# A change to a kernel

A Trainium2 kernel in raw Bass. Each change is traced through the code before it is run; then its result is given, and at the end why.

## The inputs

From the reference program:

~~~python
D_MODEL = 1024
BATCH = 1
SEQ = 256
DEPTH = 1
GRID_W = 64
CTX_LEN = 256
NA_HEADS = 8
NA_HEAD_DIM = 64
NA_WIDTH = NA_HEADS * NA_HEAD_DIM
NA_KH = 8
NA_KW = 16
DN_HEADS = 8
DN_DK = 64
DN_DV = 64
DN_QK_W = DN_HEADS * DN_DK
DN_WIDTH = DN_HEADS * DN_DV
DN_CONV_W = 2 * DN_QK_W + DN_WIDTH
DN_CHUNK = 64
CONV_K = 3
ROPE_BASE = 10000.0
EPS = 1e-6
PROJ_WIDTH = 4 * NA_WIDTH + DN_CONV_W + DN_WIDTH + 4 * DN_HEADS + 2 * D_MODEL
DEPTH_2 = 2
CHUNK = 64
SGU_GROUPS = 4
SGU_GROUP_DIM = 64
SGU_WIDTH = SGU_GROUPS * SGU_GROUP_DIM
SGU_BLOCK = 128
RET_HEADS = 4
RET_KDIM = 64
RET_VDIM = 64
POOL_WINDOWS = (2, 4, 8, 16)
POOL_GROUP_DIM = 64
POOL_WIDTH = 4 * POOL_GROUP_DIM
MLA_HEADS = 4
MLA_Q_RANK = 256
MLA_KV_RANK = 128
MLA_NOPE_DIM = 64
MLA_ROPE_DIM = 32
MLA_V_DIM = 64
Q_BLOCK = 128
N_BRANCH = 4
BRANCH_WIDTH = 256
D_FF = 2816
PLE_DIM = 256
ALPHA = (2 * DEPTH_2) ** 0.25
BETA = (8 * DEPTH_2) ** -0.25
LN_EPS = 1e-5
RMS_EPS = 1e-6
GN_EPS = 1e-5
IN_COLS = sum(IN_SIZES)
def setup_inputs(seed=0):
    out = dict(first_inputs(seed))
    for name, value in second_inputs(seed + 1).items():
        if name != "x":
            out[name + "_2"] = value
    return out
def setup_inputs(seed=0):
    import zlib
    import numpy as np
    out = dict(_drawn_inputs(seed))
    spreads = {}
    factors = {'ctx': 4.095,
     'mod_b': 8.0,
     'norm_w': 8.0,
     'na_q_norm': 8.0,
     'na_k_norm': 8.0,
     'na_rpb': 8.0,
     'dn_A_log': 2.939,
     'dn_norm_w': 8.0,
     'sgu_ln_g_2': 8.0,
     'sgu_ln_b_2': 8.0,
     'sgu_b_2': 3.332,
     'pool_scale_2': 5.162,
     'mla_q_norm_2': 8.0,
     'mla_kv_norm_2': 8.0}
    for name, (base, spread) in spreads.items():
        noise = np.random.default_rng([zlib.crc32(name.encode()), seed]).standard_normal(out[name].shape)
        drawn = base * np.exp(spread * noise) if base else spread * noise
        out[name] = jnp.asarray(drawn.astype(out[name].dtype))
    for name, factor in factors.items():
        out[name] = (out[name] * factor).astype(out[name].dtype)
    return out
~~~

## The kernel

This version passes the check below. Parts that the changes do not touch are left out, as marked.

~~~python
import concourse.bass as bass
from concourse import mybir
from contextlib import ExitStack
import numpy as np
P = 128
T = 256
D = 1024
KD = D // P
LAYERS = 2
FF = 2816
FK = FF // P
FB = FF // 256
H1, HD = 8, 64
RING = 4
SLOT = 4 * 512
# ... lines 16 to 24 left out
for _name, _width in [("level_f", 2 * P), ("level_b", 2 * P), ("block", 8), ("unit", 64), ("na_mask", 64), ("cos", 2 * 32), ("sin", 2 * 32)]:
# ... lines 26 to 60 left out
def build(nc, stream, const, const_2, par1, par2, ln_params, rpb_bands, x_in, ctx_in, positions, out):
# ... lines 62 to 68 left out
    with ctx:
        def sb(name, cols, dt=f32):
            return ctx.enter_context(nc.sbuf_tensor(name, [P, cols], dt))
        sems = {}
        def S(name):
            if name not in sems:
                sems[name] = ctx.enter_context(nc.semaphore(name))
            return sems[name]
# ... lines 77 to 110 left out
        def K(name, a=0, b=None):
            at, width = CONST[name] if name in CONST else CONST_2[name]
            return cst[:, at + a:at + (width if b is None else b)]
# ... lines 114 to 116 left out
        ident = K("ident")
# ... lines 118 to 137 left out
        U = [Z, Z + 8192]
        gm = [carve(u, 8, P) for u in U]
        Bm = [carve(u + 1024, 8, P) for u in U]
        Xi = [carve(u + 2048, 8, P) for u in U]
        Xt = [carve(u + 3072, 8, P) for u in U]
# ... lines 143 to 149 left out
        Lt = [[ring[:, s % RING * SLOT + 1024 * d:s % RING * SLOT + 1024 * d + 1024]
# ... lines 151 to 158 left out
        Xp = spare(1600, 256)
        xtmp = spare(1856, 256)
        Xc = [spare(2112 + 128 * d, 128).rearrange("p (h c) -> p h c", c=16) for d in range(2)]
# ... lines 162 to 195 left out
        on = tiny(2, 8)
# ... lines 197 to 265 left out
        def changing(x, d, lev):
            v = x.rearrange("p h (g x s) -> p h g x s", x=2, s=2 ** lev)
# ... lines 268 to 277 left out
        def moved(eng, name):
            b, use = groups[name]
            eng.wait_ge(empty[b], use + 1)
        def summed(eng, name):
            b, use = groups[name]
            eng.wait_ge(full[b], use + 1)
# ... lines 284 to 292 left out
        block = ctx.enter_context(nc.Block())
        @block.tensor
        def _(pe):
# ... lines 296 to 311 left out
            def owe(ins, sem=None):
                if sem is not None:
                    ins.then_inc(sem, 1)
                elif state["owed"]:
# ... lines 316 to 412 left out
                for t in range(4):
                    tr(o[:, t * P:(t + 1) * P], cact[:, c % 2, t * P:(t + 1) * P], sem if t == 3 else None)
            for blk in range(3):
                w, done = chunks(KD, keep=True)
                for j in range(4):
                    c = blk * 4 + j
                    o, sem = open_bank(("dn", c))
                    for k in range(KD):
                        if c == 0:
                            moved(pe, ("xnT", k))
                        mm(o, w(k)[:, j * P:(j + 1) * P], hT[:, k, :], k == 0, k == KD - 1,
                           sem if k == KD - 1 else None)
                    if c >= 1:
                        dn_transpose(c - 1)
                done()
            w, done = chunks(KD, 32)
            o, sem = open_bank("ba")
            for t in range(4):
                for k in range(KD):
                    mm(o[:, t * 32:(t + 1) * 32], hT[:, k, t * P:(t + 1) * P], w(k), k == 0, k == KD - 1,
                       sem if t == 3 and k == KD - 1 else None)
            done("ba")
            dn_transpose(11)
            split_gemm("naq", hT_hi, hT_lo, [0, 1], KD)
            split_gemm("nak", hT_hi, hT_lo, [0, 1, 2, 3], KD)
            split_gemm("nav", hT_hi, hT_lo, [0, 1, 2, 3], KD)
            split_gemm("naz", hT_hi, hT_lo, [0, 1], KD)
            split_gemm("dnz", hT_hi, hT_lo, [0, 1], KD)
            for b in range(4):
                split_gemm(f"g1_{b}", hT_hi, hT_lo, [0, 1], KD)
            pe.wait_ge(S("qk_ready"), 1)
            for t in range(4):
                o, sem = open_bank(("dkT", t))
                for p in range(4):
                    tr(o[:, p * P:(p + 1) * P], dntok[:, t, 512 + p * P:512 + (p + 1) * P], sem if p == 3 else None)
            for t in range(2):
                o, sem = open_bank(("dqT", t))
                for p in range(4):
                    tr(o[:, p * P:(p + 1) * P], dntok[:, t, p * P:(p + 1) * P], sem if p == 3 else None)
            pe.wait_ge(S("g_ready"), 1)
            o, sem = open_bank("gc")
            gc = o[:, 0:192].rearrange("p (t n) -> p t n", n=48)
            for n, (m, d) in enumerate([("upper_incl", 0), ("lower_incl", 1), ("lower", 0), ("upper", 1),
                                        ("ones", 0), ("ones", 1)]):
                mm(gc[:, :, n * 8:n * 8 + 8], K(m), lg[:, :, d * 8:d * 8 + 8], sem=sem if n == 5 else None)
            def two(name, n, d, body, parity=False):
                for half in range(2):
                    o, sem = open_bank((name, n, d, half))
                    for i in range(4):
                        body(2 * i + half if parity else 4 * half + i, o[:, i * P:(i + 1) * P], sem if i == 3 else None)
            def decays(n):
                for d in range(2):
                    u = 2 * n + d
                    pe.wait_ge(S("gm"), u + 1)
                    incl = K("upper_incl") if d == 0 else K("lower_incl")
                    two("Et", n, d, lambda h, o, sem: mm(o, gm[d][:, h, :], incl, sem=sem))
                    pe.wait_ge(S("kb"), u + 1)
                    o, sem = open_bank(("kbT", n, d))
                    for p in range(4):
                        tr(o[:, p * P:(p + 1) * P], kb[d][:, p * P:(p + 1) * P], sem if p == 3 else None)
            def key_products(n):
                for d in range(2):
                    t = ORDER[d][n]
                    moved(pe, ("kbT", n, d))
                    def kk(h, o, sem):
                        r = slice(64 * (h % 2), 64 * (h % 2) + 64)
                        mm(o, dkT[r, h // 2, t * P:(t + 1) * P], kbT[d][r, h // 2, :], sem=sem)
# ... lines 480 to 486 stand in the diff
                    else:
                        moved(pe, ("Z4", n, d))
                    o, sem = open_bank((f"Y{lev}", n, d))
                    for h in range(8):
                        mm(o[:, h * 64:(h + 1) * 64].rearrange("p (g s) -> p g s", s=2 ** lev), Bm[d][:, h, :],
                           changing(Xi[d], d, lev)[:, h, :, :], sem=sem if h == 7 else None)
                for d in range(2):
                    moved(pe, (f"Y{lev}", n, d))
                    if lev == 5:
                        moved(pe, ("XT4", n, d, 0))
                        moved(pe, ("XT4", n, d, 1))
                    o, sem = open_bank((f"Z{lev}", n, d))
                    for h in range(8):
                        mm(o[:, h * 64:(h + 1) * 64], Xt[d][:, h, :], Yl[d][:, h * 64:(h + 1) * 64],
                           sem=sem if h == 7 else None)
                for d in range(2):
                    moved(pe, (f"Z{lev}", n, d))
                    two(f"XT{lev}", n, d, lambda h, o, sem: tr(o, Xi[d][:, h, :], sem))
            def last_level(n):
                for d in range(2):
                    a, c = early[d], late[d]
                    moved(pe, ("Z5", n, d))
                    o, sem = open_bank(("Y6", n, d))
                    for h in range(8):
                        mm(o[c, h * 64:(h + 1) * 64], Lt[n % 2][d][a, h, c], Xi[d][a, h, a], sem=sem if h == 7 else None)
                for d in range(2):
                    a, c = early[d], late[d]
                    moved(pe, ("Y6", n, d))
                    moved(pe, ("XT5", n, d, 0))
                    moved(pe, ("XT5", n, d, 1))
                    o, sem = open_bank(("Z6", n, d))
                    for h in range(8):
                        mm(o[a, h * 64:(h + 1) * 64], Yl[d][c, h * 64:(h + 1) * 64], Xt[d][c, h, c],
                           sem=sem if h == 7 else None)
            def state_products(n):
                for d in range(2):
                    t = ORDER[d][n]
                    if n:
                        moved(pe, ("SU", n - 1, d))
                        o, sem = open_bank(("KS", n, d))
                        for p in range(4):
                            mm(o[:, p * P:(p + 1) * P], dkT[:, p, t * P:(t + 1) * P], sblk[:, d, p, :],
                               sem=sem if p == 3 else None)
                if n == 2:
                    moved(pe, ("dqT", 0))
                    moved(pe, ("dqT", 1))
                for d in range(2):
                    t = ORDER[d][n]
                    if t < 2:
                        o, sem = open_bank(("QS", n, d))
                        for p in range(4):
                            mm(o[:, p * P:(p + 1) * P], dqT[:, p, t * P:(t + 1) * P], sblk[:, d, p, :],
                               sem=sem if p == 3 else None)
                for d in range(2):
                    t = ORDER[d][n]
                    if t < 2:
                        def kq(h, o, sem):
                            r = slice(64 * (h % 2), 64 * (h % 2) + 64)
                            mm(o, dkT[r, h // 2, t * P:(t + 1) * P], dqT[r, h // 2, t * P:(t + 1) * P], sem=sem)
                        two("KQ", n, d, kq, True)
            for t in range(4):
                moved(pe, ("dkT", t))
            decays(0)
            key_products(0)
            for n in range(4):
                for d in range(2):
                    pe.wait_ge(S("X16"), 2 * n + d + 1)
                    two("X1", n, d, lambda h, o, sem: tr(o, (Xi if d else Xt)[d][:, h, :], sem))
# ... lines 555 to 572 left out
                for d in range(2):
                    pe.wait_ge(S("R"), 2 * n + d + 1)
                    moved(pe, ("Z6", n, d))
                    o, sem = open_bank(("VN", n, d))
                    for h in range(8):
                        mm(o[:, h * 64:(h + 1) * 64], Xt[d][:, h, :], Rr[d][:, h * 64:(h + 1) * 64],
                           sem=sem if h == 7 else None)
                for d in range(2):
                    t = ORDER[d][n]
                    moved(pe, ("VN", n, d))
# ... lines 583 to 632 left out
            def merged_features(half):
                to_features("m1T", lambda t, k: m1[:, t, k * P:(k + 1) * P], "m1", None, (2 * half, 2 * half + 1))
# ... lines 635 to 640 left out
            for i in range(16):
                if i == 2:
                    pe.wait_ge(S("gdiag"), 2)
                    for half in range(2):
                        o, sem = open_bank(("gbc", half))
                        mm(o, K("ones"), m1[:, half, 0:512], sem=sem)
# ... lines 647 to 661 left out
            for half in range(2):
                for q in range(2):
                    moved(pe, ("m1T", 2 * half + q))
                for cb in range(2):
                    w, done = chunks(4)
                    for k in range(4):
                        for t, (o, sem) in enumerate(outs[cb]):
                            mm(o, m1T[:, 4 * half + k, t * P:(t + 1) * P], w(k), half == 0 and k == 0,
                               half == 1 and k == 3, sem if half == 1 and k == 3 else None)
                    done((f"wo1_{cb}", 1) if half else None)
                    if half == 0 and cb == 0:
# ... lines 673 to 694 left out
            for L in range(LAYERS):
# ... lines 696 to 722 left out
                for q in range(2):
                    o, sem = open_bank((f"pl{L}", q))
                    for i in range(2):
                        g = 2 * q + i
                        pm = K("pool_mean", g * 384, (g + 1) * 384)
# ... lines 728 to 826 left out
                x_features(2)
                for cb in range(2):
                    split_gemm((f"pg{L}", cb), xT_hi, xT_lo, [0, 1], KD, pairs=None if cb else f"xT{L}2")
                pe.wait_ge(S(f"pT_lo{L}"), 1)
                source = split_chunks()
                for cb in range(2):
                    split_gemm((f"pp{L}", cb), pT_hi, pT_lo, [0, 1], 2, 512, source, 2 * cb)
                source[1](((f"pp{L}", 1), 1))
                ffn(L, 2)
            assert state["slot"] == SLOTS_1 + LAYERS * SLOTS_L, state
            for t, s in enumerate(BIAS_SLOTS):
                slot_free[s] = S("nmx"), 8 * t + 8
        @block.sync
        def _(sp):
            sp.dma_start(pr1[:, :], par1).then_inc(S("par_first_in"), 16)
            for s in range(SLOTS_1 + LAYERS * SLOTS_L):
                if s >= RING:
                    freed(sp, s - RING)
                if s in LT_SLOTS:
                    for d in range(2):
                        summed(sp, ("Y6", 3, d))
                if s in BIAS_SLOTS:
                    t = BIAS_SLOTS.index(s)
                    for r in range(2):
                        row = 2 * t + r
                        sp.dma_start(bias[t][64 * r:64 * r + 64, :, :], rpb_bands[:, :, (3 - row) * 64:(7 - row) * 64])\
                          .then_inc(S("bias_in"), 16)
                    continue
                sp.dma_start(ring[:, (s % RING) * SLOT:(s % RING + 1) * SLOT],
                             stream[s - len([x for x in BIAS_SLOTS if x < s]), :, :])\
                  .then_inc(S(f"slot{s % RING}_loaded"), 16)
        @block.gpsimd
        def _(pool):
            pool.dma_start(xtok, x_in.rearrange("(t p) f -> p t f", p=P)).then_inc(S("x_in"), 16)
            pool.dma_start(ctxtok, ctx_in.rearrange("(t p) f -> p t f", p=P)).then_inc(S("ctx_in"), 16)
            pool.dma_start(cst[:, 0:CONST_FIRST], const).then_inc(S("const_in"), 16)
            pool.dma_start(pos_i[:, :], positions).then_inc(S("pos_in"), 16)
            parted = [0]
            def part(upto):
                while parted[0] < min(upto, SPLIT_1):
                    j = parted[0]
                    s = SPLIT_SLOTS[j] % RING
                    for i in range(2):
                        pool.wait_ge(S("w_hi_done"), 2 * j + i + 1)
                        at = i * SLOT // 2, (i + 1) * SLOT // 2
                        hi, lo = parts(j)
                        nc.gpsimd.tensor_tensor(lo[:, at[0]:at[1]], ring[:, s * SLOT + at[0]:s * SLOT + at[1]],
                                                hi[:, at[0]:at[1]].bitcast(f32), ALU.subtract)\
                            .then_inc(S("w_lo_first"), 1)
                    parted[0] += 1
            part(SPLIT_1)
            pool.wait_ge(S("const_in"), 16)
            mul = lambda o, a, b: nc.gpsimd.tensor_tensor(o, a, b, ALU.mult)
            pool.wait_ge(S("g_ready"), 1)
            pool.wait_ge(S("qk_ready"), 1)
            pool.wait_ge(S("beta"), 1)
            summed(pool, ("g1_3", 1))
            def keys(t):
                return dntok[:, t, 512:1024].rearrange("p (h e) -> p h e", e=64)
            def scaled(n):
                for d in range(2):
                    t = ORDER[d][n]
                    if n:
                        for half in range(2):
                            summed(pool, ("Et", n - 1, d, half))
                        summed(pool, ("kbT", n - 1, d))
                    mask = K("lower") if d == 0 else K("upper")
                    mul(gm[d][:, :, :], lg[:, t, d * 8:d * 8 + 8].unsqueeze(2).to_broadcast([P, 8, P]),
# ... lines 895 to 901 stand in the diff
                    scaled(n + 1)
                for d in range(2):
                    t = ORDER[d][n]
                    if t < 2:
                        for half in range(2):
                            moved(pool, ("KK", n, d, half))
                        incl = K("upper_incl") if d == 0 else K("lower_incl")
                        mul(Et[n % 2][d], Et[n % 2][d], incl.unsqueeze(1).to_broadcast([P, 8, P])).then_inc(S("Etm"), 1)
                for d in range(2):
                    t = ORDER[d][n]
                    if n < 3:
                        if n:
                            summed(pool, ("SU", n - 1, d))
                        mul(kdec[d].rearrange("p (h e) -> p h e", e=64), keys(t),
                            egc[:, t, 16 + d * 8:24 + d * 8].unsqueeze(2).to_broadcast([P, 8, 64]))\
                            .then_inc(S("kdec"), 1)
                if n == 0:
                    pool.wait_ge(S("bias_in"), 16 * 4)
                    for t in range(2):
# ... lines 921 to 926 stand in the diff
            for L in range(LAYERS):
                if L:
                    pool.wait_ge(S(f"x{L}0_tok"), 2)
                else:
                    pool.wait_ge(S("x00"), 4)
                    pool.dma_start(cst[:, CONST_COMMON:CONST_COLS], const_2).then_inc(S("const2_in"), 16)
                pool.dma_start(pr2, par2[L, :, :]).then_inc(S(f"par{L}_in"), 16)
                ln_load(L, 1)
                for which in (1, 2):
                    pool.wait_ge(S(f"x{L}{which}_tok"), 2)
                    ln_load(L, which + 1)
        @block.scalar
        def _(act):
            chain = [0]
            def note(ins):
                chain[0] += 1
                ins.then_inc(S("act_chain"), 1)
            def link(ins):
                note(ins)
                act.wait_ge(S("act_chain"), chain[0])
            A = nc.scalar.activation
            def copy(o, i):
                return A(o, i, ACT.Copy)
            def by128(ps):
                return ps.rearrange("p (a b) -> p a b", b=P)
            def evacuate(name, o, view=None):
                ps, free = take(act, name)
                copy(o, ps if view is None else view(ps)).then_inc(free, 1)
            act.wait_ge(S("par_first_in"), 16)
            A(silu_c[:, :, :], P1("c").rearrange("p (k c) -> p k c", c=2), ACT.Silu).then_inc(S("silu_c"), 1)
            act.wait_ge(S("x_in"), 16)
            act.wait_ge(S("ctx_in"), 16)
            for t in range(4):
                src = xtok[:, t, :] if t < 2 else ctxtok[:, t - 2, :]
                link(A(sq[:, t, :], src, ACT.Square, accum_out=ss1[:, t:t + 1]))
            act.wait_ge(S("eps"), 3)
            A(rs1[:, 0:4], ss1[:, 0:4], ACT.Sqrt, bias=eps6, scale=1.0 / D).then_inc(S("rs1"), 1)
            act.wait_ge(S("modv"), 1)
            for k in range(KD):
                ps, free = take(act, ("xnT", k))
                for i in range(2):
                    ins = A(hT[:, k, i * T:(i + 1) * T], ps[:, i * T:(i + 1) * T], ACT.Identity,
                            bias=modv[:, k, i:i + 1], scale=hscale[:, k, i:i + 1])
                    if i == 1:
                        ins.then_inc(free, 1)
            act.wait_ge(S("pads"), 2)
            def to_tokens(c):
                evacuate(("dnt", c), dntok[:, :, c * P:(c + 1) * P], by128)
            headed = [0]
            def head(upto):
                while headed[0] < upto:
                    j = headed[0]
                    slot = SPLIT_SLOTS[j]
                    loaded(act, slot)
                    if j >= HALVES:
                        freed(act, SPLIT_SLOTS[j - HALVES])
                    for i in range(2):
                        at = (slot % RING) * SLOT + i * SLOT // 2
                        copy(parts(j)[0][:, i * SLOT // 2:(i + 1) * SLOT // 2], ring[:, at:at + SLOT // 2])\
                            .then_inc(S("w_hi_done"), 1)
                    headed[0] += 1
            for c in range(13):
                if c < 12:
                    if c >= 2:
                        act.wait_ge(S("conv"), c - 1)
                    evacuate(("dn", c), raw[:, c % 2, :, 1:257], lambda ps: ps.rearrange("p (s t) -> p s t", s=2))
                if c >= 1:
                    act.wait_ge(S("conv"), c)
                    if c >= 3:
                        summed(act, ("dnt", c - 3))
# ... lines 997 to 1041 left out
            def decays(n):
                for d in range(2):
                    if n > 1 and ORDER[d][n - 2] < 2:
                        summed(act, ("PO", n - 2, d))
                    for half in range(2):
                        ps, free = take(act, ("Et", n, d, half))
                        A(Et[n % 2][d][:, 4 * half:4 * half + 4, :], by128(ps), ACT.Exp).then_inc(free, 1)
                    evacuate(("kbT", n, d), kbT[d], by128)
            def level(n, lev):
                for d in range(2):
                    evacuate((f"Y{lev}", n, d), Yl[d])
                for d in range(2):
                    for half in range(2):
                        evacuate((f"XT{lev}", n, d, half), Xt[d][:, 4 * half:4 * half + 4, :], by128)
            decays(0)
            for n in range(4):
                for d in range(2):
                    for half in range(2):
                        evacuate(("X1", n, d, half), (Xt if d else Xi)[d][:, 4 * half:4 * half + 4, :], by128)
# ... lines 1061 to 1072 left out
                for d in range(2):
                    ps, free = take(act, ("Z6", n, d))
                    A(Xt[d][early[d], :, late[d]], ps[early[d], :].rearrange("p (h e) -> p h e", e=64), ACT.Copy,
                      scale=-1.0).then_inc(free, 1)
                for d in range(2):
                    evacuate(("VN", n, d), Vn[d])
# ... lines 1079 to 1081 left out
            for i in range(18):
                if i == 16:
                    o1_features((2, 3))
                if i >= 2:
                    if i >= 5:
                        summed(act, ("nao", i - 5))
# ... lines 1088 to 1092 left out
                if i == 4:
                    for half in range(2):
                        evacuate(("gbc", half), gate_bc[:, half * 512:(half + 1) * 512])
# ... lines 1096 to 1133 left out
            for L in range(LAYERS):
# ... lines 1135 to 1224 left out
                def probs(h):
                    if h >= 2:
                        summed(act, (f"mo{L}", h - 2))
# ... lines 1228 to 1255 left out
        @block.vector
        def _(dve):
            chain = [0]
            def note(ins):
                chain[0] += 1
                ins.then_inc(S("dve_chain"), 1)
            def link(ins):
                note(ins)
                dve.wait_ge(S("dve_chain"), chain[0])
            V_ = nc.vector
            def mul(o, a, b):
                return V_.tensor_tensor(o, a, b, ALU.mult)
# ... lines 1268 to 1273 left out
            def wide(v, e):
                return v.unsqueeze(2).to_broadcast([v.shape[0], v.shape[1], e])
            def over(v, n):
                return v.unsqueeze(1).to_broadcast([v.shape[0], n, v.shape[1]])
# ... lines 1278 to 1280 left out
            note(V_.memset(sblk, 0.0))
# ... lines 1282 to 1286 left out
            for t in range(2):
                link(V_.tensor_scalar(ang[:, t, :], K("inv_freq"), posf[:, t:t + 1], None, ALU.mult))
# ... lines 1289 to 1315 left out
            summed(dve, "ba")
# ... lines 1317 to 1321 left out
            add(zz, pv[:, :, 16:32], over(P1("dt_bias"), 4)).then_inc(free, 1)
# ... lines 1323 to 1326 left out
            for t in range(4):
                link(mul(sq[:, t, :], dntok[:, t, 0:1024], dntok[:, t, 0:1024]))
                note(V_.tensor_reduce(hn[:, t, :], heads(sq[:, t, :]), AX, ALU.add))
            dve.wait_ge(S("dve_chain"), chain[0])
            V_.tensor_scalar(hn, hn, 0.0, None, ALU.add).then_inc(S("hn"), 1)
            moved(dve, ("nak", 3))
            for j in range(6):
                src = naq[:, j, :] if j < 2 else nak[:, j - 2, :]
                link(mul(sq[:, j % 4, 0:512], src, src))
                note(V_.tensor_reduce(nan_[:, j, :], heads(sq[:, j % 4, 0:512]), AX, ALU.add))
            dve.wait_ge(S("dve_chain"), chain[0])
# ... lines 1338 to 1345 left out
            for t in range(2):
# ... lines 1347 to 1349 left out
                cos = K("cos", t * 32, t * 32 + 32).rearrange("p (g e) -> p g e", e=16).unsqueeze(1).to_broadcast([P, 16, 2, 16])
                sin = K("sin", t * 32, t * 32 + 32).rearrange("p (g e) -> p g e", e=16).unsqueeze(1).to_broadcast([P, 16, 2, 16])
                a, b = v[:, :, :, 0, :], v[:, :, :, 1, :]
                note(mul(tmp[0], a, cos))
                note(mul(tmp[1], b, sin))
                note(mul(tmp[2], b, cos))
                link(mul(tmp[3], a, sin))
                note(sub(a, tmp[0], tmp[1]))
                ins = add(b, tmp[2], tmp[3])
                if t:
                    ins.then_inc(S("qk_ready"), 1)
            dve.wait_ge(S("ez"), 2)
            V_.tensor_scalar(az, ez, 1.0, None, ALU.add).then_inc(S("e1"), 1)
            dve.wait_ge(S("e1"), 1)
            dve.wait_ge(S("ln1p"), 1)
            link(V_.tensor_scalar(az, az, -1.0, None, ALU.add))
            link(mul(t16, t16, ez))
            link(V_.tensor_scalar(lg, az, 0.0, None, ALU.is_equal))
            link(add(az, az, lg))
            link(mul(lg, lg, ez))
            link(V_.reciprocal(az, az))
            link(mul(t16, t16, az))
            link(add(t16, t16, lg))
            link(V_.scalar_tensor_tensor(t16, zz, 0.0, t16, ALU.max, ALU.add))
            link(V_.tensor_scalar(alog, alog, -1.0, None, ALU.mult))
            mul(lg, t16, over(alog, 4)).then_inc(S("g_ready"), 1)
            for j in range(6):
                dst = naq[:, j, :] if j < 2 else nak[:, j - 2, :]
                link(mul(heads(dst), heads(dst), wide(nan2[:, j, :], 64)))
                ins = mul(heads(dst), heads(dst), over(P1("q_norm" if j < 2 else "k_norm"), 8))
                ins.then_inc(S("na_norm"), 1)
            dve.wait_ge(S("na_norm"), 6)
            V_.tensor_scalar(nmx[:, 0:2], rs1[:, 0:2], 0.0, None, ALU.mult).then_inc(S("na_ready"), 1)
            def halves(name, n, d, body, parity=False):
                for half in range(2):
                    ps, free = take(dve, (name, n, d, half))
                    body(slice(half, 8, 2) if parity else slice(4 * half, 4 * half + 4), ps.rearrange("p (a b) -> p a b", b=P)).then_inc(free, 1)
            def lower(n):
                for d in range(2):
                    for half in range(2):
                        moved(dve, ("Et", n, d, half))
                    halves("KK", n, d, lambda h, ps: mul(Lt[n % 2][d][:, h, :], ps, Et[n % 2][d][:, h, :]), True)
            def invert(n):
                for d in range(2):
                    for half in range(2):
                        moved(dve, ("KK", n, d, half))
                    for q in range(4):
                        r = slice(32 * q, 32 * q + 32)
                        note(V_.transpose(Lp[d][r, 0:256].rearrange("p (a x) -> p a x", x=32),
                                          Lt[n % 2][d][r, :, r].rearrange("p h (a c) -> p a h c", c=4)))
                x4 = Xp.rearrange("p (g j c) -> p g j c", j=16, c=4)
                note(V_.tensor_copy(x4, K("unit").rearrange("p (j c) -> p j c", c=4).unsqueeze(1)
                                    .to_broadcast([P, 4, 16, 4])))
                dve.wait_ge(S("dve_chain"), chain[0])
                u5 = Uf.rearrange("p (d b j i) -> p d b j i", d=2, b=2, i=16)
                for d in range(2):
                    diagonal = Lp[d].rearrange("p (b x) -> p b x", x=144)[:, :, 0:128]\
                        .rearrange("p b (a r) -> p b a r", r=32)[:, :, :, 0:16]
                    for c in range(4):
                        if d:
                            o = u5[:, d, :, :, :].rearrange("p b (a c) i -> p b a c i", c=4)[:, :, :, c, :]
                        else:
                            o = u5[:, d, :, :, :].rearrange("p b j (a c) -> p b a j c", c=4)[:, :, :, :, c]
                        note(V_.stream_shuffle(o, diagonal, [x // 4 * 4 + c for x in range(32)]))
                dve.wait_ge(S("dve_chain"), chain[0])
                u4 = Uf.rearrange("p (g j i) -> p g j i", j=16, i=16)
                for i in range(15, 0, -1):
                    c = i // 4
                    tmp = xtmp[:, 0:16 * i].rearrange("p (g j c) -> p g j c", g=4, c=4)[:, :, :, c:4]
                    link(mul(tmp, u4[:, :, 0:i, i].unsqueeze(3).to_broadcast([P, 4, i, 4 - c]),
# ... lines 1420 to 1442 stand in the diff
                    x = changing(Xi[d], d, lev)
# ... lines 1444 to 1450 stand in the diff
                if n < 3:
                    lower(n + 1)
                for d in range(2):
                    t = ORDER[d][n]
                    v = heads(dntok[:, t, 1024:1536])
                    R = heads(Rr[d])
                    bt = wide(beta[:, t, d * 8:d * 8 + 8], 64)
                    cum = wide(egc[:, t, d * 8:d * 8 + 8], 64)
                    if n:
                        ps, free = take(dve, ("KS", n, d))
                        mul(R, heads(ps), cum).then_inc(free, 1)
                        moved(dve, ("KS", n, d))
                        link(sub(R, v, R))
                        mul(R, R, bt).then_inc(S("R"), 1)
                    else:
                        mul(R, v, bt).then_inc(S("R"), 1)
                for d in range(2):
                    t = ORDER[d][n]
                    cum = wide(egc[:, t, d * 8:d * 8 + 8], 64)
                    if t < 2:
                        ps, free = take(dve, ("QS", n, d))
                        if n == 2:
                            mul(heads(odn[:, t, :]), heads(ps), cum).then_inc(free, 1)
                        else:
                            mul(heads(dtmp), heads(ps), cum).then_inc(free, 1)
                            moved(dve, ("QS", n, d))
                            link(add(odn[:, t, :], odn[:, t, :], dtmp))
                for d in range(2):
                    if ORDER[d][n] < 2:
                        dve.wait_ge(S("Etm"), 2 * (n - 2) + d + 1)
                        halves("KQ", n, d, lambda h, ps: mul(Et[n % 2][d][:, h, :], Et[n % 2][d][:, h, :], ps), True)
# ... lines 1482 to 1488 stand in the diff
                        whole = egc[:, t, 32 + 8 * d:40 + 8 * d].rearrange("p (a x) -> p a x", x=2)
                        ps, free = take(dve, ("SU", n, d))
                        pv = ps.rearrange("p (a b) -> p a b", b=P)
                        for x in range(2):
                            r = slice(64 * x, 64 * x + 64)
                            s = sblk[r, d, :, 64 * x:64 * x + 64]
                            if n:
                                link(mul(s, s, wide(whole[r, :, x], 64)))
                                ins = add(s, s, pv[r, :, 64 * x:64 * x + 64])
                            else:
                                ins = V_.tensor_copy(s, pv[r, :, 64 * x:64 * x + 64])
                            if x:
                                ins.then_inc(free, 1)
                    if t < 2:
                        if n == 2:
                            moved(dve, ("QS", n, d))
                        ps, free = take(dve, ("PO", n, d))
                        add(odn[:, t, :], odn[:, t, :], ps).then_inc(free, 1)
                        moved(dve, ("PO", n, d))
            sq2 = mtmp
            first = lambda cb: slice(cb * 512, (cb + 1) * 512)
            def gated(br, cb, t):
                ps, free = take(dve, (f"u{br}{cb}", t))
                gt = gates1[:, t, br * 1024 + cb * 512:br * 1024 + (cb + 1) * 512]
                o = m1[:, t, first(cb)]
                if br == 1:
                    mul(o, ps, gt).then_inc(free, 1)
                else:
                    mul(mtmp[:, 0:512], ps, gt).then_inc(free, 1)
                    moved(dve, (f"u0{cb}", t))
                    moved(dve, (f"u1{cb}", t))
                    add(o, o, mtmp[:, 0:512]).then_inc(S("m1"), 1)
                    dve.wait_ge(S("m1"), 2 * cb + t + 1)
            def attended(t):
                mul(ona[:, t, :], ona[:, t, :], naz[:, t, :]).then_inc(S("ona_out"), 1)
            dve.wait_ge(S("bias"), 2)
            for i in range(20):
                if i < 16:
                    t, h = divmod(i, 8)
                    b, use = groups[("nas", i)]
                    summed(dve, ("nas", i))
                    ps = bank(b)
                    link(add(ps[:, 0:T], ps[:, 0:T], bias[t][:, h, :]))
                    V_.tensor_reduce(nmx[:, i:i + 1], ps, AX, ALU.max, negate=True).then_inc(S("nmx"), 1)
                if i >= 4:
                    t, h = divmod(i - 4, 8)
                    moved(dve, ("nas", i - 4))
                    link(V_.reciprocal(rinv[:, i - 4:i - 3], rsum[:, i - 4:i - 3]))
                    ps, free = take(dve, ("nao", i - 4))
                    V_.tensor_scalar(ona[:, t, h * 64:(h + 1) * 64], ps[:, 0:64], rinv[:, i - 4:i - 3], None, ALU.mult)\
                        .then_inc(free, 1)
                if i == 1:
                    for half in range(2):
                        gcol = modv[:, 16 + 4 * half:20 + 4 * half, 0]
                        mul(m1[:, half, 0:512].rearrange("p (a b) -> p a b", b=P), over(ident, 4), wide(gcol, P))\
                            .then_inc(S("gdiag"), 1)
                if i == 4:
                    for t in range(2):
                        link(mul(sq2[:, 0:512], odn[:, t, :], odn[:, t, :]))
                        link(V_.tensor_reduce(hn[:, t, 0:8], heads(sq2[:, 0:512]), AX, ALU.add))
                    V_.tensor_scalar(hn[:, 2, 0:8], hn[:, 1, 0:8], 0.0, None, ALU.mult).then_inc(S("on"), 1)
                if i == 9:
                    dve.wait_ge(S("on2"), 1)
                    link(V_.reciprocal(on, on))
                    for t in range(2):
                        link(mul(heads(odn[:, t, :]), heads(odn[:, t, :]), wide(on[:, t, :], 64)))
                        link(mul(heads(odn[:, t, :]), heads(odn[:, t, :]), over(P1("dn_norm"), 8)))
                        mul(odn[:, t, :], odn[:, t, :], dnz[:, t, :]).then_inc(S("odn_out"), 1)
# ... lines 1557 to 1591 left out
            def x_features(L, which):
                for q in range(4):
# ... lines 1594 to 1596 left out
                    if L or which:
                        value = xT_sum[:, 2 * q:2 * q + 2, :]
                        for i in range(2):
                            gain, shift = ln_column(L, which, 2 * q + i)
                            note(V_.tensor_scalar(value[:, i, :], ps[:, i * T:(i + 1) * T], gain, shift,
                                                  ALU.mult, ALU.add))
                        dve.wait_ge(S("dve_chain"), chain[0])
                    hi = xT_hi[:, 2 * q:2 * q + 2, :]
                    sub(xT_lo[:, 2 * q:2 * q + 2, :], value, hi.bitcast(f32)).then_inc(free, 1)
            def stats(L, which, t, half):
                link(V_.bn_stats(st6[:, t, 6 * half:6 * half + 6], xtok[:, t, half * 512:(half + 1) * 512]))
                if half:
# ... lines 1609 to 1626 left out
            def ffn(L, f, j, after):
# ... lines 1628 to 1632 left out
                for cb in range(FB):
                    part(j + 2 * cb + 4)
                    for t in range(2):
                        if cb >= 2:
                            summed(dve, (f"hT{L}{f}", cb - 2))
# ... lines 1638 to 1655 left out
            for L in range(LAYERS):
# ... lines 1657 to 1674 left out
                note(mul(wsgu, par("sgu_w").rearrange("p (g t) -> p g t", t=P), over(K("upper_incl"), 4)))
# ... lines 1676 to 1681 left out
                for t in range(2):
# ... lines 1683 to 1686 left out
                    cos, sin = (over(cs2[:, t, i, 0:32], 8) for i in range(2))
                    tmp = [rot[:, i // 2, (i % 2) * 256:(i % 2 + 1) * 256].rearrange("p (h e) -> p h e", e=32)
                           for i in range(4)]
                    note(mul(tmp[0], a, cos))
                    note(mul(tmp[1], b, sin))
                    note(mul(tmp[2], b, cos))
                    link(mul(tmp[3], a, sin))
                    note(sub(a, tmp[0], tmp[1]))
# ... lines 1695 to 1712 left out
                for t in range(2):
# ... lines 1714 to 1716 left out
                    note(mul(rt4[:, 0, 0:16], a, cos))
                    note(mul(rt4[:, 1, 0:16], b, sin))
                    note(mul(rt4[:, 2, 0:16], b, cos))
                    link(mul(rt4[:, 3, 0:16], a, sin))
                    note(sub(kpe[:, t, 0:16], rt4[:, 0, 0:16], rt4[:, 1, 0:16]))
                    link(add(kpe[:, t, 16:32], rt4[:, 2, 0:16], rt4[:, 3, 0:16]))
                part(at + 15)
                for t in range(2):
# ... lines 1725 to 1728 left out
                    note(mul(yb[:, t, 0:256], yb[:, t, 0:256], prj[:, t, 0:256]))
                part(at + 17)
                dve.wait_ge(S("const2_in"), 16)
                for h in range(4):
                    ps, free = take(dve, (f"rs{L}", h))
                    mul(RP[:, h, :], ps[:, 0:384], K("ret_mask", h * 384, (h + 1) * 384)).then_inc(free, 1)
                for t in range(2):
# ... lines 1736 to 1739 left out
                    cos, sin = (over(cs2[:, t, i, 32:48], 4) for i in range(2))
                    tmp = [rt4[:, i, :].rearrange("p (h e) -> p h e", e=16) for i in range(4)]
                    note(mul(tmp[0], a, cos))
                    note(mul(tmp[1], b, sin))
                    note(mul(tmp[2], b, cos))
                    link(mul(tmp[3], a, sin))
                    note(sub(a, tmp[0], tmp[1]))
                    link(add(b, tmp[2], tmp[3]))
                    k = mla_k[:, t, :].rearrange("p (h e) -> p h e", e=96)
                    V_.tensor_copy(k[:, :, 64:96], over(kpe[:, t, :], 4)).then_inc(S(f"mqk{L}"), 1)
# ... lines 1750 to 1772 left out
                for h in range(5):
                    if h < 4:
                        if h == 2:
                            part(at + 27)
                        if h >= 2:
                            summed(dve, (f"mpT{L}", h - 2))
                        ps, free = take(dve, (f"ms{L}", h))
                        s = msc[:, h % 2, :]
                        add(s, ps[:, 0:384], K("mla_mask")).then_inc(free, 1)
                        moved(dve, (f"ms{L}", h))
                        note(V_.tensor_reduce(mmx[:, h % 2, 0:1], s[:, 0:P], AX, ALU.max, negate=True))
# ... lines 1784 to 1844 left out
        @block.sync
# ... lines 1846 to 1870 left out
def constants():
# ... lines 1872 to 1876 left out
    c["level_f"] = np.concatenate(levels, axis=1)
    c["level_b"] = np.concatenate([m.T for m in levels], axis=1)
    c["block"] = i[:, None] // 16 == np.arange(8)
# ... lines 1880 to 1975 left out
~~~

## The check

Each version is built for the chip and then run in the instruction-level simulator with its race detector on. The run must end, and the outputs must be finite and agree with the reference within bounds. A version can fail by a data race, a semaphore race, a deadlock, NaN or inf, wrong values, a read of memory that it has not written, or a refusal by the build. The simulator fills memory that was never written with NaN and refuses most reads of bytes that still belong to an earlier tile.

## Change 1, to the kernel above

~~~diff
--- before.py
+++ after.py
@@ -480,7 +480,7 @@
                     two("KK", n, d, kk, True)
             def level(n, lev):
                 for d in range(2):
-                    pe.wait_ge(S("Bt"), 4 * n + 2 * (lev - 4) + d + 1)
+                    pe.wait_ge(S(f"Bt{lev}"), 2 * n + d + 1)
                     if lev == 4:
                         moved(pe, ("X1", n, d, 0))
                         moved(pe, ("X1", n, d, 1))
@@ -895,7 +895,23 @@
                         mask.unsqueeze(1).to_broadcast([P, 8, P])).then_inc(S("gm"), 1)
                     mul(kb[d].rearrange("p (h e) -> p h e", e=64), keys(t),
                         beta[:, t, d * 8:d * 8 + 8].unsqueeze(2).to_broadcast([P, 8, 64])).then_inc(S("kb"), 1)
+            def expand(n):
+                for d in range(2):
+                    pool.wait_ge(S("Xc"), 2 * n + d + 1)
+                    if n:
+                        summed(pool, ("VN", n - 1, d))
+                    mul((Xi if d else Xt)[d].rearrange("p h (b c) -> p h b c", c=16),
+                        Xc[d].unsqueeze(2).to_broadcast([P, 8, 8, 16]),
+                        K("block").unsqueeze(1).unsqueeze(3).to_broadcast([P, 8, 8, 16])).then_inc(S("X16"), 1)
+                for d in range(2):
+                    for half in range(2):
+                        moved(pool, ("KK", n, d, half))
+                    if n:
+                        summed(pool, ("Y5", n - 1, d))
+                    lm = "level_f" if d == 0 else "level_b"
+                    mul(Bm[d], Lt[n % 2][d], K(lm, 0, P).unsqueeze(1).to_broadcast([P, 8, P])).then_inc(S("Bt4"), 1)
             scaled(0)
+            expand(0)
             moved(pool, "gc")
             for n in range(4):
                 if n < 3:
@@ -921,6 +937,8 @@
                         b64 = bias[t].rearrange("p h (y c) -> p (h y) c", c=64)
                         nc.gpsimd.tensor_tensor(b64, b64, K("na_mask").unsqueeze(1).to_broadcast([P, 32, 64]), ALU.add)\
                             .then_inc(S("bias"), 1)
+                if n < 3:
+                    expand(n + 1)
             def ln_load(L, which):
                 pool.dma_start(lnp, ln_params[L, (which - 1) * 2 * D:which * 2 * D].rearrange("(a b) -> a b", b=D)
                                .partition_broadcast(P)).then_inc(S("ln_in"), 16)
@@ -1420,23 +1438,15 @@
                              x4[:, :, i, c:4].unsqueeze(2).to_broadcast([P, 4, i, 4 - c])))
                     link(sub(x4[:, :, 0:i, c:4], x4[:, :, 0:i, c:4], tmp))
                 for d in range(2):
-                    note(V_.transpose(Xc[d].rearrange("p h (a c) -> p a h c", c=4),
-                                      Xp[:, 128 * d:128 * d + 128].rearrange("p (x a) -> p a x", a=4)))
-                dve.wait_ge(S("dve_chain"), chain[0])
-                for d in range(2):
                     if n:
-                        summed(dve, ("VN", n - 1, d))
-                    mul((Xi if d else Xt)[d].rearrange("p h (b c) -> p h b c", c=16),
-                        Xc[d].unsqueeze(2).to_broadcast([P, 8, 8, 16]),
-                        K("block").unsqueeze(1).unsqueeze(3).to_broadcast([P, 8, 8, 16])).then_inc(S("X16"), 1)
+                        dve.wait_ge(S("X16"), 2 * (n - 1) + d + 1)
+                    V_.transpose(Xc[d].rearrange("p h (a c) -> p a h c", c=4),
+                                 Xp[:, 128 * d:128 * d + 128].rearrange("p (x a) -> p a x", a=4)).then_inc(S("Xc"), 1)
             def coupling(n, lev):
                 for d in range(2):
                     lm = "level_f" if d == 0 else "level_b"
-                    if lev == 5:
-                        summed(dve, ("Y4", n, d))
-                    elif n:
-                        summed(dve, ("Y5", n - 1, d))
-                    mul(Bm[d], Lt[n % 2][d], over(K(lm, (lev - 4) * P, (lev - 3) * P), 8)).then_inc(S("Bt"), 1)
+                    summed(dve, ("Y4", n, d))
+                    mul(Bm[d], Lt[n % 2][d], over(K(lm, (lev - 4) * P, (lev - 3) * P), 8)).then_inc(S("Bt5"), 1)
             def update(n, lev):
                 for d in range(2):
                     ps, free = take(dve, (f"Z{lev}", n, d))
@@ -1444,7 +1454,6 @@
                     sub(x, x, ps.rearrange("p (h g s) -> p h g s", h=8, s=2 ** lev)).then_inc(free, 1)
             lower(0)
             invert(0)
-            coupling(0, 4)
             for n in range(4):
                 coupling(n, 5)
                 update(n, 4)
@@ -1482,7 +1491,6 @@
                 update(n, 5)
                 if n < 3:
                     invert(n + 1)
-                    coupling(n + 1, 4)
                 for d in range(2):
                     t = ORDER[d][n]
                     if n < 3:
~~~

### Trace

**Step 1. The hunks.**
- PE `level`: the wait `Bt >= 4n+2(lev-4)+d+1` becomes `Bt4` or `Bt5` at `2n+d+1`.
- Pool: new `expand(n)` reads `Xc`, `block`, `Lt[n%2]` and `level_*`; it writes `Xt[0]`, `Xi[1]` and `Bm[d]`; it increments `X16` and `Bt4`. It is called after `scaled(0)` and, for n = 0, 1, 2, at the end of the Pool trip as `expand(n+1)`.
- DVE `invert`: the broadcast multiply and the `VN` wait go away; the transposes now wait on `X16` for reuse and increment `Xc`.
- DVE `coupling`: only level 5 remains, incrementing `Bt5`; both calls of `coupling(.., 4)` are removed.

**Step 2. Counts.** `Xc` gets two DVE increments per n: 1, 2 at n=0; 3, 4 at n=1; 7, 8 at n=3. Pool waits `2n+d+1`: 1, 2, then 3, 4, last 7, 8. `X16` gets the same totals from Pool, and PE still waits `2n+d+1`. `Bt4` gets 2 per n from Pool and `Bt5` 2 per n from DVE. Each semaphore has one incrementing engine. With a single shared `Bt`, two engines would have fed one count; the split avoids that. All printed waiters on `Bt` were changed; lines 555 to 572 are left out.

**Step 3. Does `expand(0)` block its own supplier?** It waits for `Xc >= 1`. DVE reaches that through `lower(0)` and `invert(0)`, which need `Et` and `KK` at n=0. PE `decays(0)` needs `gm` and `kb` at 1 and 2, both from `scaled(0)`, issued earlier on Pool. `key_products(0)` needs `kbT`, evacuated by ACT. The wait on `gc` comes after `expand(0)`, but it is only a Pool wait; Pool evacuates no PSUM bank. No cycle closes here.

**Step 4. The middle trip, Pool n=1.** Order: `scaled(2)`, no `Etm` because `ORDER[d][1]` is not below 2 (the `Etm` index starts at n=2), `kdec(1)` after `SU(0,d)`, then `expand(2)`. `expand(2)` needs `Xc >= 5`, from DVE `invert(2)` in its trip 1. That needs `lower(2)`, hence `KK(2)`, hence `gm` and `kb` of `scaled(2)`, already issued on Pool. It also waits for `VN(1)`, which needs `R(1)`, and DVE issues that before `invert(2)`. `SU(1)` needs `kdec(1)`, issued before the `expand`.

At n=2, DVE waits for `Etm >= 1, 2` before `update(2,5)` and `invert(3)`; Pool issues those multiplies before `expand(3)`. At n=3 there is no `expand`, and `scaled(3)` was issued in trip 2.

**Step 5. Can the bias wait stall it?** At n=0 Pool waits `bias_in >= 64` before `expand(1)`. Formerly this wait already stood before `scaled(2)`; now it also gates X1 of n=1. The SP copies wait for `freed(sp, s-RING)` and, only for `LT_SLOTS`, for `Y6(3)`. If the bias copies stood behind `Y6(3)`, `scaled(2)` could never have run, so they stand before it. The printed large products from `naq` to `g1_3` precede the recurrence. The exact slot numbers and lines 555 to 572 are left out, so a product inside trip 1 cannot be excluded from the print, but none appears.

**Step 6. `Xc`.** The transposes read `Xp` after the last `link(sub(x4...))`, which waits on the chain, so the same-engine read after write is covered. The removed chain wait covered `Xc` being read by DVE; Pool now waits on `Xc` incremented by the transpose itself. Reuse: DVE at n=1 waits `X16 >= 1` for d=0 and 2 for d=1, precisely the Pool reads of those buffers. `Xp`, `xtmp` and `Xc` occupy 1600, 1856 and 2112 onward, so they do not meet one another. Rewriting `Xp` in `invert(n+1)` comes after DVE has waited for `Z4(n)`, which follows `X16(n)` and thus both transposes.

**Step 7. `Xt[0]` and `Xi[1]`.** Among the old readers and writers at n-1 are PE `XT5`, `Y6`, `VN`, ACT's `Z6` write and DVE's `update(.,5)`. `summed(pool, ("VN", n-1, d))` stands before the write. `VN` was issued after `moved` of `Z6`, and `Y6` after `moved` of `Z5`, so all of them are behind it. The TensorE page of the Trainium skill states that matmuls complete in program order. At n=0 Pool has everything DVE had waited for, through `Xc`.

The following readers are PE transposes after `X16`. ACT then writes `Xi[0]` and `Xt[1]` after the bank is full. DVE touches `Xi` only after `Z4`.

**Step 8. `Bm` and `Lt`.** Pool writes `Bm[d]` after `Y5(n-1,d)`, the last reader of the level-5 contents. DVE rewrites it for level 5 after `Y4(n,d)`, which itself waited for `Bt4`. Both directions are ordered. Pool reads `Lt[n%2]` after `moved(pool, ("KK", n, d, half))`, and that release is attached to the multiply in `lower` that writes `Lt`. The next writer is `lower(n+2)`, after `update(n+1,4)`, hence after `Y4(n)` and the Pool read. The slot reload waits for `Y6(3)`, later than `Bt4` of n=3.

**Step 9. What depended on the removed DVE waits?** `VN(n)` reads `Rr[d]`; DVE rewrites it at n+1 only after `take` and `moved` of `KS(n+1)`, which PE issues after `VN(n)`. `sblk` is protected by the `SU` bank. `Y5(n-1)` protected only `Bm`, now in Pool. `coupling(n,5)` with its `Y4` wait is the first level write by DVE.

**Step 10. Operands and constants.** All inputs and outputs are SBUF, so the GpSimd ban on PSUM is respected. The multiply has three free dimensions, as the DVE form had, and nothing steps partitions outside dim 0. Each Q7 core handles its own partitions, and the new multiplies stay partition to partition. `const_in >= 16` precedes them; `level_*` and `block` sit in the table list of the first part. The `const_2` load follows `x00 >= 4`, long after. Two more semaphore names exist net; the total cannot be formed from the print. No SBUF is added.

**Step 11. Weighing.** No fault was found. The riskiest access is Pool's write of `Xt[0]` and `Xi[1]` for the next chunk while PE finishes the last; it is closed by `summed(pool, ("VN", n - 1, d))`. The remaining risks are a cycle through left-out lines or spare-region sharing. The forecast is that this version passes.

Verdict before the run: it passes the check (chance of passing: 87 in 100).

### Result

The version passed the check. It also gave the right result on a Trainium2 chip.

## Why change 1 passed

A near version failed with a semaphore race:

~~~text
SemaphoreRace: DVE (I-13292) increments semaphore 132:Bt from 14 to 15 and is not ordered after PE (I-2218)'s wait for it >= 14, which can be met by Pool (I-10251) (incremented it to 14) and also by this update: on hardware the wait may pass after either.
~~~

From that version to this one:

~~~diff
--- before.py
+++ after.py
@@ -481,5 +481,5 @@
             def level(n, lev):
                 for d in range(2):
-                    pe.wait_ge(S("Bt"), 4 * n + 2 * (lev - 4) + d + 1)
+                    pe.wait_ge(S(f"Bt{lev}"), 2 * n + d + 1)
                     if lev == 4:
                         moved(pe, ("X1", n, d, 0))
@@ -910,5 +910,5 @@
                         summed(pool, ("Y5", n - 1, d))
                     lm = "level_f" if d == 0 else "level_b"
-                    mul(Bm[d], Lt[n % 2][d], K(lm, 0, P).unsqueeze(1).to_broadcast([P, 8, P])).then_inc(S("Bt"), 1)
+                    mul(Bm[d], Lt[n % 2][d], K(lm, 0, P).unsqueeze(1).to_broadcast([P, 8, P])).then_inc(S("Bt4"), 1)
             scaled(0)
             expand(0)
@@ -1447,5 +1447,5 @@
                     lm = "level_f" if d == 0 else "level_b"
                     summed(dve, ("Y4", n, d))
-                    mul(Bm[d], Lt[n % 2][d], over(K(lm, (lev - 4) * P, (lev - 3) * P), 8)).then_inc(S("Bt"), 1)
+                    mul(Bm[d], Lt[n % 2][d], over(K(lm, (lev - 4) * P, (lev - 3) * P), 8)).then_inc(S("Bt5"), 1)
             def update(n, lev):
                 for d in range(2):
~~~

`Bm[d]` now alternates between two writing engines: Pool writes level 4 and DVE writes level 5. It holds because `level` waits on `S(f"Bt{lev}")` at `2 * n + d + 1`, so each count has one incrementing engine.

The near version kept one `Bt`. Its wait for 14 is `4 * n + 2 * (lev - 4) + d + 1` with n=3, lev=4, d=1. Pool's `expand(3)` gives 13 and 14, while DVE's `coupling(3, 5)` gives 15 and 16. DVE's d=0 increment waits only for `summed(dve, ("Y4", n, d))` with d=0. PE issues that product before it waits for 14, so nothing orders Pool's d=1 increment before DVE's. The message names this pair: DVE's update can meet the wait. PE could then read `Bm[1]` before Pool has written level 4 (consequence not run).

The deciding rule comes from the message: a wait must not be satisfiable by an update that is ordered neither after it nor after the increments it counts. In the kernel before the change, DVE issued both couplings, so its order fixed the count.

The other risk, Pool overwriting `Xt[0]` and `Xi[1]` early, is closed by `summed(pool, ("VN", n - 1, d))`. The chip run gave the right result.

The trace in hindsight. Step 2 decided it: "Each semaphore has one incrementing engine". It names the shared count as the danger, without working out the d=0/d=1 case. Steps 6 to 8 close the buffer reuse. One clause is inexact: step 9 says DVE rewrites `Rr[d]` only after `take` and `moved` of `KS(n+1)`, but the first write, `mul(R, heads(ps), cum)`, stands before that `moved`. The wait in `take` already orders it, so the conclusion holds. Step 5 rested on left-out lines and said so. Step 10's placing of `level_*` and `block` in the first constant load was a guess, since the value of `CONST_FIRST` is not printed. Step 9 leaned on the left-out call order of `state_products`. The pass settles the doubt about a cycle through unseen lines and the semaphore total, and the simulator's check found no race in the spare regions.

To carry over. When part of a semaphore's increments moves to another engine, check for each wait whether the second engine's next increment can arrive before the intended one, trying d=0 of the later level against d=1 of the earlier.
